# RWKV scan stage: moving part of the projection-weight high/low split from GpSimd to ScalarE

A Trainium2 kernel in raw Bass, reviewed for correctness before it was run.

## The reference

~~~python
import math
import jax, jax.numpy as jnp
from jax import lax
import numpy as np
D_MODEL = 1024
BATCH = 1
SEQ = 512
DEPTH = 2
CTX_LEN = 256
GRID_W = 64
HA = 8
DH_A = 64
DV_A = 2 * DH_A
D_A = HA * DV_A
ROPE_BASE = 10000.0
Q_BLOCK = 128
F_GROUPS = 4
F_GROUP_W = 128
D_F = F_GROUPS * F_GROUP_W
HC = 8
HS_C = 64
D_C = HC * HS_C
LORA_W = 64
LORA_A = 64
LORA_G = 128
D_CS = 2 * D_C + 2 * LORA_W + 2 * LORA_A
D_CO = D_C + LORA_G
N_BRANCH = 3
D_FF = 2816
CONV_W = 3
LN_EPS = 1e-5
GN_EPS = HS_C * 1e-5
HEAD_NORM_EPS = 1e-5
IN_GROUPS = (('q', HA * 2 * DH_A), ('k', HA * 2 * DH_A), ('v', D_A), ('f', D_F),
             ('cs', D_CS), ('co', D_CO), ('gate', N_BRANCH * D_MODEL))
D_IN = 2 * HA * 2 * DH_A + D_A + D_F + D_CS + D_CO + N_BRANCH * D_MODEL
kernel_name = 'hybrid_diffattn_fnet_rwkv7_prefix_block'
def _ln_plain(x):
    xf = x.astype(jnp.float32)
    mu = jnp.mean(xf, axis=-1, keepdims=True)
    var = jnp.mean(jnp.square(xf - mu), axis=-1, keepdims=True)
    return ((xf - mu) * lax.rsqrt(var + LN_EPS)).astype(x.dtype)
def _layernorm(x, g, b):
    return _ln_plain(x) * g + b
def _modulate(x, shift, scale):
    return _ln_plain(x) * (1.0 + scale) + shift
def _in_proj(h, w_in, names=None):
    out, off = {}, 0
    for name, width in IN_GROUPS:
        if names is None or name in names:
            out[name] = h @ w_in[:, off:off + width]
        off += width
    return out
def _shift_prev(x):
    return jnp.pad(x, ((0, 0), (1, 0), (0, 0)))[:, :-1]
def _shift_next(x):
    return jnp.pad(x, ((0, 0), (0, 1), (0, 0)))[:, 1:]
def _token_shift(p, mu):
    return p + mu[0] * (_shift_prev(p) - p) + mu[1] * (_shift_next(p) - p)
def _dwconv3(x, w, b):
    return w[0] * _shift_prev(x) + w[1] * x + w[2] * _shift_next(x) + b
def _rope_angles(n_tokens):
    rows = n_tokens // GRID_W
    row = jnp.repeat(jnp.arange(rows), GRID_W).astype(jnp.float32)
    col = jnp.tile(jnp.arange(GRID_W), rows).astype(jnp.float32)
    n_freq = DH_A // 4
    inv = ROPE_BASE ** (-jnp.arange(n_freq, dtype=jnp.float32) / n_freq)
    ang = jnp.stack([row[:, None] * inv, col[:, None] * inv], axis=1)
    return jnp.cos(ang), jnp.sin(ang)
def _apply_rope(x, cos, sin):
    sh = x.shape
    xr = x.reshape(sh[:-1] + (2, 2, DH_A // 4))
    x1, x2 = xr[..., 0, :], xr[..., 1, :]
    c = cos[None, :, None, None].astype(x.dtype)
    s = sin[None, :, None, None].astype(x.dtype)
    return jnp.stack([x1 * c - x2 * s, x2 * c + x1 * s], axis=-2).reshape(sh)
def _diff_attend(parts, lam):
    scale = DH_A ** -0.5
    s = jnp.concatenate([jnp.einsum('bqhcd,bkhcd->bhcqk', q, k).astype(jnp.float32) for q, k, _ in parts], axis=-1) * scale
    p = jax.nn.softmax(s, axis=-1)
    a = (p[:, :, 0] - lam * p[:, :, 1]).astype(parts[0][2].dtype)
    out, off = None, 0
    for _, k, v in parts:
        n = k.shape[1]
        t = jnp.einsum('bhqk,bkhe->bqhe', a[..., off:off + n], v)
        out = t if out is None else out + t
        off += n
    return out
def _latent_diff_attn(q, k, v, kc, vc, cos, sin, lam):
    B, T = q.shape[:2]
    qr = _apply_rope(q, cos, sin)
    kr = _apply_rope(k, cos, sin)
    nb = T // Q_BLOCK
    def to_blocks(t):
        return jnp.moveaxis(t.reshape((B, nb, Q_BLOCK) + t.shape[2:]), 1, 0)
    def blk(qs):
        q_rot, q_plain = qs
        return _diff_attend([(q_rot, kr, v), (q_plain, kc, vc)], lam)
    o = lax.map(blk, (to_blocks(qr), to_blocks(q)))
    return jnp.moveaxis(o, 0, 1).reshape((B, T) + o.shape[3:])
def _diff_out(o, subln_g, lam_init):
    B, T = o.shape[:2]
    of = o.astype(jnp.float32)
    of = of * lax.rsqrt(jnp.mean(jnp.square(of), axis=-1, keepdims=True) + HEAD_NORM_EPS) * subln_g * (1.0 - lam_init)
    return of.reshape(B, T, D_A).astype(o.dtype)
def _fourier(pf):
    B, T, _ = pf.shape
    z = jnp.fft.fftn(pf.astype(jnp.float32).reshape(B, T, F_GROUPS, F_GROUP_W), axes=(1, 3), norm='ortho')
    return z.real.reshape(B, T, D_F).astype(pf.dtype)
def _heads(t):
    return t.reshape(t.shape[:-1] + (HC, HS_C))
def _l2norm_heads(t):
    th = _heads(t).astype(jnp.float32)
    th = th / jnp.maximum(jnp.sqrt(jnp.sum(jnp.square(th), axis=-1, keepdims=True)), 1e-12)
    return th.reshape(t.shape).astype(t.dtype)
def _two(t):
    return jnp.broadcast_to(t, (2,) + t.shape)
def _dir_stack(t):
    return _heads(jnp.stack([t[0], jnp.flip(t[1], axis=1)]))
def _wkv_scan(decay, kd, v, kk, b, s0, r=None):
    xs = [decay, kd, v, kk, b] + ([r] if r is not None else [])
    xs = tuple(jnp.moveaxis(t.astype(jnp.float32), 2, 0) for t in xs)
    def step(s, inp):
        w_t, k_t, v_t, kk_t, b_t = inp[:5]
        sk = jnp.einsum('dbhvk,dbhk->dbhv', s, kk_t)
        s = s * w_t[..., None, :] - sk[..., None] * b_t[..., None, :] + v_t[..., None] * k_t[..., None, :]
        y = jnp.einsum('dbhvk,dbhk->dbhv', s, inp[5]) if len(inp) == 6 else None
        return s, y
    s_fin, y = lax.scan(step, s0.astype(jnp.float32), xs)
    return s_fin, (None if y is None else jnp.moveaxis(y, 0, 2))
def _rwkv_state_inputs(cs, lp):
    B, T, _ = cs.shape
    k, v, wd, ad = jnp.split(cs, [D_C, 2 * D_C, 2 * D_C + 2 * LORA_W], axis=-1)
    wd = wd.reshape(B, T, 2, LORA_W)
    ad = ad.reshape(B, T, 2, LORA_A)
    wlog = -jax.nn.softplus(-(lp['w0'][:, None, None, :] + jnp.einsum('btdr,drc->dbtc', jnp.tanh(wd), lp['w2'])).astype(jnp.float32)) - 0.5
    decay = jnp.exp(-jnp.exp(wlog))
    a = jax.nn.sigmoid(lp['a0'][:, None, None, :] + jnp.einsum('btdr,drc->dbtc', ad, lp['a2']))
    kk = _l2norm_heads(k * lp['k_k'])
    kd = k * (1.0 + (a - 1.0) * lp['k_a'])
    b = kk * a
    return v, decay, kd, kk, b
def _rwkv_branch(cs, co, s0, lp, want_out):
    B, T, _ = cs.shape
    v, decay, kd, kk, b = _rwkv_state_inputs(cs, lp)
    scan_in = [_dir_stack(t) for t in (decay, kd, _two(v), _two(kk), b)]
    if not want_out:
        s_fin, _ = _wkv_scan(*scan_in, s0)
        return s_fin, None
    r, gd = jnp.split(co, [D_C], axis=-1)
    s_fin, y = _wkv_scan(*scan_in, s0, r=_dir_stack(_two(r)))
    y = y[0] + jnp.flip(y[1], axis=1)
    mu = jnp.mean(y, axis=-1, keepdims=True)
    var = jnp.mean(jnp.square(y - mu), axis=-1, keepdims=True)
    yn = (y - mu) * lax.rsqrt(var + GN_EPS) * _heads(lp['ln_w']) + _heads(lp['ln_b'])
    bonus = jnp.sum(_heads(r)[None] * _heads(kd) * lp['r_k'], axis=(0, -1))[..., None] * _heads(v)
    g = jax.nn.sigmoid(gd) @ lp['g2']
    return s_fin, (yn.astype(v.dtype) + bonus).reshape(B, T, D_C) * g
def _merge(gate_pre, o_a, o_f, o_c, lp):
    g = jax.nn.sigmoid(gate_pre).reshape(gate_pre.shape[:-1] + (N_BRANCH, D_MODEL))
    y = g[..., 0, :] * (o_a @ lp['w_pa']) + g[..., 1, :] * (o_f @ lp['w_pf']) + g[..., 2, :] * (o_c @ lp['w_pc'])
    return y @ lp['w_o']
def _ctx_mixer(hc, lp, lam, lam_init, want_out):
    B, L, _ = hc.shape
    P = _in_proj(hc, lp['w_in'], None if want_out else ('k', 'v', 'cs'))
    k = P['k'].reshape(B, L, HA, 2, DH_A)
    v = P['v'].reshape(B, L, HA, DV_A)
    cs = _token_shift(P['cs'], lp['mu'][:, :D_CS])
    s0 = jnp.zeros((2, B, HC, HS_C, HS_C), jnp.float32)
    if not want_out:
        s_fin, _ = _rwkv_branch(cs, None, s0, lp, False)
        return (k, v, s_fin), None
    co = _token_shift(P['co'], lp['mu'][:, D_CS:])
    s_fin, o_c = _rwkv_branch(cs, co, s0, lp, True)
    q = P['q'].reshape(B, L, HA, 2, DH_A)
    o_a = _diff_out(_diff_attend([(q, k, v)], lam), lp['subln'], lam_init)
    o_f = _fourier(P['f'])
    return (k, v, s_fin), _merge(P['gate'], o_a, o_f, o_c, lp)
def _latent_mixer(h, lp, lam, lam_init, cache, cos, sin):
    kc, vc, s_ctx = cache
    B, T, _ = h.shape
    P = _in_proj(h, lp['w_in'])
    q = P['q'].reshape(B, T, HA, 2, DH_A)
    k = P['k'].reshape(B, T, HA, 2, DH_A)
    v = P['v'].reshape(B, T, HA, DV_A)
    o_a = _diff_out(_latent_diff_attn(q, k, v, kc, vc, cos, sin, lam), lp['subln'], lam_init)
    o_f = _fourier(P['f'])
    cs = _token_shift(P['cs'], lp['mu'][:, :D_CS])
    co = _token_shift(P['co'], lp['mu'][:, D_CS:])
    _, o_c = _rwkv_branch(cs, co, s_ctx, lp, True)
    return _merge(P['gate'], o_a, o_f, o_c, lp)
def _conv_ffn(h, lp):
    u, g = jnp.split(h @ lp['ffn_up'], 2, axis=-1)
    g = _dwconv3(g, lp['ffn_conv'], lp['ffn_conv_b'])
    return (jax.nn.gelu(g, approximate=False) * u) @ lp['ffn_down']
def setup_inputs(seed: int = 0) -> dict:
    key = jax.random.key(seed)
    ks = iter(jax.random.split(key, 40))
    f32 = jnp.float32
    L, D = DEPTH, D_MODEL
    beta = (8.0 * DEPTH) ** -0.25
    def nrm(shape, scale):
        return scale * jax.random.normal(next(ks), shape, f32)
    def unif(shape, lo, hi):
        return jax.random.uniform(next(ks), shape, f32, lo, hi)
    return {
        'x': nrm((BATCH, SEQ, D), 1.0),
        'c': nrm((BATCH, D), 1.0),
        'ctx': nrm((BATCH, CTX_LEN, D), 1.0),
        'c_ctx': nrm((D,), 1.0),
        'ada_w': nrm((L, D, 6 * D), 0.5 * D ** -0.5),
        'ada_b': nrm((L, 6 * D), 0.01),
        'w_in': nrm((L, D, D_IN), D ** -0.5),
        'lam_qk': nrm((L, 4, DH_A), 0.1),
        'subln_g': 1.0 + nrm((L, DV_A), 0.02),
        'tshift_mu': unif((L, 2, D_CS + D_CO), 0.0, 0.5),
        'rw_w0': unif((L, 2, D_C), -5.0, 0.0),
        'rw_w2': nrm((L, 2, LORA_W, D_C), 0.5 * LORA_W ** -0.5),
        'rw_a0': nrm((L, 2, D_C), 0.5),
        'rw_a2': nrm((L, 2, LORA_A, D_C), 0.5 * LORA_A ** -0.5),
        'rw_g2': nrm((L, LORA_G, D_C), LORA_G ** -0.5),
        'rw_kk': 1.0 + nrm((L, D_C), 0.1),
        'rw_ka': 1.0 + nrm((L, D_C), 0.1),
        'rw_rk': nrm((L, HC, HS_C), 0.1),
        'rw_lnw': 1.0 + nrm((L, D_C), 0.02),
        'rw_lnb': nrm((L, D_C), 0.02),
        'w_pa': nrm((L, D_A, D), D_A ** -0.5),
        'w_pf': nrm((L, D_F, D), D_F ** -0.5),
        'w_pc': nrm((L, D_C, D), D_C ** -0.5),
        'w_o': nrm((L, D, D), beta * D ** -0.5),
        'ln1_g': 1.0 + nrm((L, D), 0.02),
        'ln1_b': nrm((L, D), 0.02),
        'ffn_up': nrm((L, D, 2 * D_FF), D ** -0.5),
        'ffn_conv': nrm((L, CONV_W, D_FF), CONV_W ** -0.5),
        'ffn_conv_b': nrm((L, D_FF), 0.02),
        'ffn_down': nrm((L, D_FF, D), beta * D_FF ** -0.5),
        'ln2_g': 1.0 + nrm((L, D), 0.02),
        'ln2_b': nrm((L, D), 0.02),
    }
def reference(x, c, ctx, c_ctx, ada_w, ada_b, w_in, lam_qk, subln_g, tshift_mu,
              rw_w0, rw_w2, rw_a0, rw_a2, rw_g2, rw_kk, rw_ka, rw_rk, rw_lnw, rw_lnb,
              w_pa, w_pf, w_pc, w_o, ln1_g, ln1_b, ffn_up, ffn_conv, ffn_conv_b, ffn_down,
              ln2_g, ln2_b):
    alpha = (2.0 * DEPTH) ** 0.25
    cos, sin = _rope_angles(x.shape[1])
    xc = ctx
    for i in range(DEPTH):
        last = i == DEPTH - 1
        lam_init = 0.8 - 0.6 * math.exp(-0.3 * i)
        lq = lam_qk[i].astype(jnp.float32)
        lam = jnp.exp(jnp.sum(lq[0] * lq[1])) - jnp.exp(jnp.sum(lq[2] * lq[3])) + lam_init
        lp = {'w_in': w_in[i], 'subln': subln_g[i], 'mu': tshift_mu[i],
              'w0': rw_w0[i], 'w2': rw_w2[i], 'a0': rw_a0[i], 'a2': rw_a2[i], 'g2': rw_g2[i],
              'k_k': rw_kk[i], 'k_a': rw_ka[i], 'r_k': rw_rk[i], 'ln_w': rw_lnw[i], 'ln_b': rw_lnb[i],
              'w_pa': w_pa[i], 'w_pf': w_pf[i], 'w_pc': w_pc[i], 'w_o': w_o[i],
              'ffn_up': ffn_up[i], 'ffn_conv': ffn_conv[i], 'ffn_conv_b': ffn_conv_b[i], 'ffn_down': ffn_down[i]}
        mod = [m[:, None, :] for m in jnp.split(jax.nn.silu(c) @ ada_w[i] + ada_b[i], 6, axis=-1)]
        mod_c = jnp.split(jax.nn.silu(c_ctx) @ ada_w[i] + ada_b[i], 6, axis=-1)
        cache, ctx_mix = _ctx_mixer(_modulate(xc, mod_c[0], mod_c[1]), lp, lam, lam_init, not last)
        lat_mix = _latent_mixer(_modulate(x, mod[0], mod[1]), lp, lam, lam_init, cache, cos, sin)
        x = _layernorm(alpha * x + mod[2] * lat_mix, ln1_g[i], ln1_b[i])
        x = _layernorm(alpha * x + mod[5] * _conv_ffn(_modulate(x, mod[3], mod[4]), lp), ln2_g[i], ln2_b[i])
        if not last:
            xc = _layernorm(alpha * xc + mod_c[2] * ctx_mix, ln1_g[i], ln1_b[i])
            xc = _layernorm(alpha * xc + mod_c[5] * _conv_ffn(_modulate(xc, mod_c[3], mod_c[4]), lp), ln2_g[i], ln2_b[i])
    return x
_drawn_inputs = setup_inputs
def setup_inputs(seed=0):
    import zlib
    import numpy as np
    out = dict(_drawn_inputs(seed))
    spreads = {}
    factors = {'ctx': 3.386,
     'ada_b': 8.0,
     'lam_qk': 8.0,
     'subln_g': 43.045,
     'rw_w2': 8.0,
     'rw_a0': 6.398,
     'rw_a2': 7.756,
     'rw_kk': 8.0,
     'rw_ka': 6.442,
     'rw_rk': 3.454,
     'rw_lnw': 64.0,
     'rw_lnb': 52.939,
     'ffn_conv_b': 21.412}
    for name, (base, spread) in spreads.items():
        noise = np.random.default_rng([zlib.crc32(name.encode()), seed]).standard_normal(out[name].shape)
        drawn = base * np.exp(spread * noise) if base else spread * noise
        out[name] = __import__('jax').numpy.asarray(drawn.astype(out[name].dtype))
    for name, factor in factors.items():
        out[name] = (out[name] * factor).astype(out[name].dtype)
    return out
~~~

## The kernel before

This version passed the check below.

Parts that the change does not touch are left out, as marked.

~~~python
import math
from contextlib import ExitStack, contextmanager
import numpy as np
import concourse.bass as bass
from concourse import mybir
F32 = mybir.dt.float32
I32 = mybir.dt.int32
F32R = mybir.dt.float32r
ALU = mybir.AluOpType
ACT = mybir.ActivationFunctionType
AX = mybir.AxisListType
P = 128
D_MODEL, SEQ, CTX_LEN, DEPTH, GRID_W = 1024, 512, 256, 2, 64
TOK = SEQ + CTX_LEN
KT = D_MODEL // P
LT, CT = SEQ // P, CTX_LEN // P
NT = LT + CT
HA, DH_A, DV = 8, 64, 128
F_GROUPS, F_GROUP_W = 4, 128
D_F = F_GROUPS * F_GROUP_W
HC, HS_C = 8, 64
D_C = HC * HS_C
CTILES = D_C // P
LORA_G = 128
D_CS = 2 * D_C + 4 * 64
D_CO = D_C + LORA_G
D_FF = 2816
FT = D_FF // P
LN_EPS, GN_EPS, HEAD_EPS = 1e-5, HS_C * 1e-5, 1e-5
ALPHA = (2.0 * DEPTH) ** 0.25
DECAY = math.exp(-0.5)
OFF_Q, OFF_K, OFF_V = 0, D_MODEL, 2 * D_MODEL
OFF_F = 3 * D_MODEL
OFF_C = OFF_F + D_F
OFF_G = OFF_C + D_CS + D_CO
C = 64
GCOL = CTILES * P
PA = dict(ada_b=0, mu0=48, mu1=63, w0=78, a0=86, kk=94, ka=98, rk=102, lnw=106, lnb=110, subln=114, end=115)
PB = dict(conv=0, conv_b=3 * FT, c=4 * FT, c_ctx=4 * FT + KT, end=4 * FT + 2 * KT)
R_K, R_V, R_W, R_A, R_R, R_G, R_KK, N_RAW = 0, 4, 8, 9, 10, 14, 15, 19
J_V, J_F, J_G, J_Q, J_K, N_PROJ = 0, 8, 12, 36, 44, 52
FILLERS = (((J_V, OFF_V, 4), (J_F, OFF_F, 2), (J_G, OFF_G, 2)),
           ((J_Q, OFF_Q, 2), (J_K, OFF_K, 2), (J_G + 4, OFF_G + 4 * P, 5)))
LEVELS = (1, 2, 4, 8, 16, 32)
# ... lines 45 to 79 left out
def stage(nc, done=None):
    sems = {}
    def sem(name):
        if name not in sems:
            sems[name] = nc.alloc_semaphore(nc.get_next_instruction_name() + "_" + name)
# ... lines 85 to 95 left out
def program(nc, A, out):
    with ExitStack() as top:
        def sb(scope, name, shape, dt=F32):
            return scope.enter_context(nc.sbuf_tensor(nc.get_next_instruction_name() + "_" + name, shape, dt))
        ps = top.enter_context(nc.psum_tensor("ps", [P, 4096], F32))
        bank = lambda b, n=512, o=0: ps[:, b * 512 + o:b * 512 + o + n]
        x_keep = nc.dram_tensor("x_keep", [P, NT, D_MODEL], F32).ap()
        raw_d = nc.dram_tensor("raw_d", [P, N_RAW, TOK], F32).ap()
        sg_d = nc.dram_tensor("sg_d", [P, 2, 2, CTILES, TOK], F32).ap()
        rot_d = nc.dram_tensor("rot_d", [2 * HA, P, SEQ], F32).ap()
        y_d = nc.dram_tensor("y_d", [P, 2, CTILES, TOK], F32).ap()
        rk_d = nc.dram_tensor("rk_d", [P, 2, CTILES, TOK], F32).ap()
        TWIN = P
        pair_d = nc.dram_tensor("pair_d", [N_PROJ, TWIN + 16 + P, TOK], F32).ap()
# ... lines 110 to 161 left out
        with ExitStack() as sc, stage(nc) as (block, sem):
# ... lines 163 to 206 left out
            def _(pe):
                pe.wait_ge(sem("rows_in"), 16 * len(row_src))
                pe.wait_ge(sem("const_in"), 48)
                for i, src in enumerate(rows):
# ... lines 211 to 250 left out
        def load_weights(sp, sem, rings, n, src):
            n_raw = rings[0].shape[1]
            if n >= n_raw:
                sp.wait_ge(sem("w_lo"), n - n_raw + 1)
            sp.dma_start(rings[0][:, n % n_raw, 0:src.shape[1], :], src).then_inc(sem(f"w_in{n % n_raw}"), 16)
        def split_hi(act, sem, rings, n, kt=KT):
            n_raw, n_split = rings[0].shape[1], rings[1].shape[1]
            act.wait_ge(sem(f"w_in{n % n_raw}"), 16 * (n // n_raw + 1))
            if n >= n_split:
                act.wait_ge(sem("w_used"), n - n_split + 1)
            act.activation(rings[1][:, n % n_split, 0:kt, :], rings[0][:, n % n_raw, 0:kt, :], ACT.Copy).then_inc(sem("w_hi"), 1)
        def split_lo(eng, sem, rings, n, kt=KT):
            n_raw, n_split = rings[0].shape[1], rings[1].shape[1]
            eng.wait_ge(sem("w_hi"), n + 1)
            eng.tensor_tensor(rings[2][:, n % n_split, 0:kt, :], rings[0][:, n % n_raw, 0:kt, :],
                              rings[1][:, n % n_split, 0:kt, :].bitcast(F32), ALU.subtract).then_inc(sem("w_lo"), 1)
        def fm_product(pe, dst, w, a, ks, kt, widths):
            for k in ks:
                for i, (wi, ai) in enumerate(((0, 0), (0, 1), (1, 0))):
                    for at, n in widths:
                        m = pe.matmul(dst[:, at:at + n], w[wi][:, k, :], a[ai][:, k, at:at + n],
                                      start=k == 0 and i == 0, stop=k == kt - 1 and i == 2)
            return m
        def slot(rings, n):
            n_split = rings[1].shape[1]
            return rings[1][:, n % n_split], rings[2][:, n % n_split]
        def norm(sc, block, sem, l, i_shift, i_scale, nt, h, xn, hf, rings):
# ... lines 278 to 311 left out
            def _(pe):
                pe.wait_ge(sem("n_xn"), len(by_dve))
                pe.wait_ge(sem("n_xa"), len(by_act))
                for j in range(KT):
                    if j >= 3:
# ... lines 317 to 341 left out
        BOTH = ((0, SEQ), (SEQ, CTX_LEN))
        LAT = ((0, SEQ),)
        def rwkv_inputs(l, h, last):
            mains = (R_W, R_A, 0, 1, 2, 3, R_G, 10, 11, 12, 13, 4, 5, 6, 7)
            N = len(mains)
            LORA = {p: i for i, p in enumerate((*range(6, 14), *range(19, 27)))}
            SUMS = {p: t for t, p in enumerate(range(14, 18))}
            SPREAD = {p: t for t, p in enumerate((27, 28, 29, 30))}
            with ExitStack() as s2, stage(nc) as (block, sem):
# ... lines 351 to 362 left out
                norm(s2, block, sem, l, 0, 1, NT, h, xn, rv, rings)
                src = A["w_in"][l].rearrange("(k p) n -> p k n", p=P)
                p_of = lambda n: ps[:, (n % 2) * 1024:(n % 2) * 1024 + TOK]
                side = ps[:, 2048:2048 + TOK]
                ada = [(0, m, k) for m in (1, 2) for k in range(KT)] if l == 0 else []
                ring = sb(s2, "ada_w", [P, 3, 2048]) if ada else None
                seqs = lambda t: LAT if (last and t >= 10) else BOTH
                width = lambda t: sum(w for _, w in seqs(t))
                col = lambda name, t: pa[l][:, PA[name] + t:PA[name] + t + 1]
# ... lines 372 to 375 left out
                def _(sp):
# ... lines 377 to 416 left out
                    for i in range(3):
                        sp.wait_ge(sem(f"rv_out{i}"), 16 * len(range(7 + (i - 7) % 3, N, 3)))
                    for i in range(2):
                        sp.wait_ge(sem(f"lo_out{i}"), 64)
# ... lines 421 to 483 left out
                def _(act):
                    def beside(p):
                        if p in LORA:
                            i = LORA[p]
                            which, t, (at, n) = i // 8, i // 2 % 4, BOTH[i % 2]
                            act.wait_ge(sem("lora_mm"), i + 1)
                            if i >= 4 and i % 2 == 0:
                                act.wait_ge(sem(f"lo_out{i // 2 % 2}"), 16 * (i // 4))
                            for d in range(2):
# ... lines 493 to 498 left out
                    for n in range(N):
# ... lines 500 to 505 left out
                        w = width(mains[n])
                        act.activation(raw(n)[:, 0:w], p_of(n)[:, 0:w], ACT.Copy,
                                       scale=mu_own[l][:, mains[n]:mains[n] + 1]).then_inc(sem("own"), 1)
                        if n == 1:
# ... lines 510 to 517 left out
                        beside(2 * n + 1)
                        if ada and n == 8:
                            ada_copy(act, sem, 0, 6)
                    if ada:
# ... lines 522 to 527 left out
                def _(dve):
# ... lines 529 to 531 left out
                    for n in range(N):
# ... lines 533 to 540 left out
                        for i, (at, w) in enumerate(seqs(t)):
                            o, p = raw(n)[:, at:at + w], p_of(n)[:, at:at + w]
                            dve.wait_ge(sem(f"prev{i}"), n + 1 if i == 0 else sum(len(seqs(mains[j])) > 1 for j in range(n + 1)))
                            m = dve.scalar_tensor_tensor(o[:, 0:w - 1], p[:, 1:w], pa[l][:, PA["mu1"] + t:PA["mu1"] + t + 1],
                                                         o[:, 0:w - 1], ALU.mult, ALU.add)
                        m.then_inc(sem("shifted"), 1)
                        if n == 9:
# ... lines 548 to 550 left out
                            dve.reciprocal(inv[:, :], inv[:, :]).then_inc(sem("inv"), 1)
                        if n == 11 and ada:
                            ada_add(dve, sem, 0, 0, 1, 7)
                        if n == N - 2:
# ... lines 555 to 559 left out
        def rwkv_scan(l, s2, h, last):
            G = [P, GCOL]
# ... lines 562 to 565 left out
            S = [sb(s2, f"S{i}", G) for i in range(3)]
            PC = sb(s2, "PC", [P, 2, 2, 2, CTILES])
# ... lines 568 to 583 left out
            rs = ada_row
            w_src = A["w_in"][l].rearrange("(k p) n -> p k n", p=P)
            N_G = NT
            at = [(SEQ, SEQ + P), (SEQ + P, SEQ)] + [(g * P, SEQ - P - g * P) for g in range(LT)]
# ... lines 588 to 591 left out
            y_before = lambda g: 2 * sum(want[:g])
            slots = []
            for g in range(N_G):
                for j, c, per in FILLERS[0 if g < CT else 1]:
                    g0 = g if g < CT else g - CT
                    slots += [(j + g0 * per + i, c + (g0 * per + i) * P, LAT if last and j not in (J_V, J_K) else BOTH) for i in range(per)]
            pieces = [(s, w) for s, (_, _, widths) in enumerate(slots) for w in widths]
            ends = [sum(p <= s for p, _ in pieces) for s in range(len(slots))]
            parts = []
            for i, (s, w) in enumerate(pieces):
# ... lines 602 to 606 left out
            n_first = 8
            share = [(len(parts) - n_first) * (g + 1) // N_G - (len(parts) - n_first) * g // N_G for g in range(N_G)]
            span, first = {("first", 0): (0, n_first)}, n_first
            for g in range(N_G):
                for p in points:
                    n = wanted[:share[g]].count(p)
                    span[p, g] = (first, first + n)
                    first += n
            assert first == len(parts)
            slot_group = [min(g for g in range(N_G) if span["end", g][1] >= [n for n, q in enumerate(parts) if q[1] == s][-1] + 1)
                          for s in range(len(slots))]
            turned = [s for s, (j, _, _) in enumerate(slots) if J_Q <= j < N_PROJ]
            stores = [sum(2 if q in turned else 1 for q in range(s % 2, s + 1, 2)) for s in range(len(slots))]
            swapped = lambda j: pair_d[j, 16:16 + 2 * TWIN].rearrange("(w u z) t -> u w z t", w=2, z=32)[:, :, 0:16, 0:SEQ]
            chunk_of = lambda d, q: q if d == 0 else 1 - q
            HT = [(hh, t) for t in range(CTILES) for hh in range(2)]
# ... lines 623 to 627 left out
            with stage(nc) as (block, sem):
                @block.sync
                def _(sp):
                    def load(s):
                        c = slots[s][1]
                        load_weights(sp, sem, rings, s, w_src[:, :, c:c + P])
                    def inputs(g):
# ... lines 635 to 667 left out
                    def fetch(s):
                        n = turned.index(s)
                        sp.wait_ge(sem(f"stored{s % 2}"), 16 * stores[s])
                        if n:
                            sp.wait_ge(sem("rot_out"), 16 * n)
                        sp.dma_start(rr[:, :], proj_d[slots[s][0], :, 0:SEQ]).then_inc(sem("turn_in"), 16)
                        for u in range(4):
                            sp.dma_start(rs[32 * u:32 * u + 32, :], swapped(slots[s][0])[u]).then_inc(sem("swap_in"), 16)
                    def put_rotated(s):
                        sp.wait_ge(sem("rot"), turned.index(s) + 1)
                        sp.dma_start(rot_d[slots[s][0] - J_Q], rr[:, :]).then_inc(sem("rot_out"), 16)
                    g_now, n_in = 0, 0
                    for s, (j, _, widths) in enumerate(slots):
                        if s + 3 < len(slots):
                            load(s + 3)
                        w = sum(w for _, w in widths)
                        sp.wait_ge(sem("result"), ends[s])
                        sp.dma_start(proj_d[j, :, 0:w], res[:, s % 2, 0:w]).then_inc(sem(f"stored{s % 2}"), 16)
                        if s in turned:
                            sp.dma_start(pair_d[j, TWIN + 16:TWIN + 16 + P, 0:SEQ], res[:, s % 2, 0:SEQ]).then_inc(sem(f"stored{s % 2}"), 16)
                        if s - 2 in turned:
                            put_rotated(s - 2)
                        if s - 1 in turned:
                            fetch(s - 1)
                        if slot_group[s] == g_now:
                            n_in += 1
                        else:
                            g_now, n_in = slot_group[s], 1
                        if n_in == 1 and g_now:
                            if want[g_now - 1]:
                                put_y(g_now - 1)
                        if n_in == (4 if g_now == 0 else 2):
                            if want[g_now]:
                                put_rk(g_now)
                            if g_now + 1 < N_G:
                                inputs(g_now + 1)
                    put_y(N_G - 1)
                    sp.wait_ge(sem("rot_out"), 16 * len(turned))
                    for s in range(len(slots) - 2, len(slots)):
                        sp.wait_ge(sem(f"stored{s % 2}"), 16 * stores[s])
                    for d in range(2):
                        sp.wait_ge(sem(f"y_out{d}"), 16 * sum(want))
                        sp.wait_ge(sem(f"rk_out{d}"), 16 * sum(want))
                @block.gpsimd
                def _(pool):
                    def split(s):
                        pool.wait_ge(sem(f"w_in{s % 3}"), 16 * (s // 3 + 1))
                        pool.tensor_copy(rings[1][:, s % 2, :, :], rings[0][:, s % 3, :, :]).then_inc(sem("w_hi"), 1)
                        split_lo(pool, sem, rings, s)
                    def rotate(s):
                        n = turned.index(s)
                        if n == 0:
                            pool.wait_ge(sem("rope"), 16)
                        pool.wait_ge(sem("turn_in"), 16 * (n + 1))
                        pool.tensor_tensor(rr[:, :], rr[:, :], rope[:, 0, :], ALU.mult).then_inc(sem("rcos"), 1)
                        pool.wait_ge(sem("swap_in"), 64 * (n + 1))
                        pool.tensor_tensor(rs[:, :], rs[:, :], rope[:, 1, :], ALU.mult).then_inc(sem("rsin"), 1)
                        pool.wait_ge(sem("rcos"), n + 1)
                        pool.wait_ge(sem("rsin"), n + 1)
                        pool.tensor_tensor(rr[:, :], rs[:, :], rr[:, :], ALU.add).then_inc(sem("rot"), 1)
                    pool.memset(S[0][:, :], 0.0).then_inc(sem("zero"), 1)
                    split(0)
                    split(1)
                    for s in range(2, len(slots)):
                        pool.wait_ge(sem("piece"), ends[s - 2])
                        split(s)
                        if s - 3 in turned:
                            rotate(s - 3)
                @block.tensor
                def _(pe):
                    def fill(point, g):
                        for i, s, (c0, n_c), ks in parts[span[point, g][0]:span[point, g][1]]:
                            if ks[0] == 0:
                                pe.wait_ge(sem("w_lo"), s + 1)
                                if i >= 2:
                                    pe.wait_ge(sem("result"), i - 1)
                            whi, wlo = slot(rings, s)
                            for k in ks:
                                for v, (w, hv) in enumerate(((whi, h[0]), (whi, h[1]), (wlo, h[0]))):
                                    m = pe.matmul(bank(6 + i % 2, n_c), w[:, k, :], hv[:, k, c0:c0 + n_c],
                                                  start=k == 0 and v == 0, stop=k == KT - 1 and v == 2)
                            if ks[-1] == KT - 1:
                                m.then_inc(sem("piece"), 1)
                    fill("first", 0)
                    for g in range(N_G):
                        want_y, R = want[g], rI[g % 2]
                        for d in range(2):
                            pe.wait_ge(sem("fm"), before(n_fm, g, d) + n_fm[g])
                            if d:
                                pe.wait_ge(sem("tm"), 8 * g + 4)
                            elif g:
                                pe.wait_ge(sem("S"), 2 * g)
                                if want[g - 1]:
# ... lines 761 to 891 left out
                            if q == 0:
                                fill("S0", g)
                        if want_y:
                            for d in range(2):
                                for t in range(CTILES):
                                    for i in range(2):
                                        q = chunk_of(d, i)
                                        for hh in range(2):
                                            m = pe.matmul(ps[rows(hh), (4 + d) * 512 + tc(t, i):(4 + d) * 512 + tc(t, i) + C],
                                                          state_of(g, q)[rows(hh), (d * CTILES + t) * C:(d * CTILES + t + 1) * C],
                                                          R[d][rows(hh), tc(t, i):tc(t, i) + C], start=True, stop=True)
                                m.then_inc(sem("YRmm"), 1)
                            fill("S1", g)
                            for d in range(2):
                                if d:
                                    pe.wait_ge(sem("S"), 2 * g + 2)
                                out = lambda i, hh, t: ps[rows(hh), (2 * d + i) * 512 + t * C:(2 * d + i) * 512 + (t + 1) * C]
                                for t in range(CTILES):
                                    for i in range(2):
                                        for hh in range(2):
                                            c0 = hc(hh, t)
                                            pe.matmul(out(i, hh, t), Vtm[d][rows(i), tc(t, hh):tc(t, hh) + C], QK[d][rows(i), c0:c0 + C],
                                                      start=t == 0, stop=False, skip_group_check=True)
                                for t in range(CTILES):
                                    for i in range(2):
                                        q = chunk_of(d, i)
                                        for hh in range(2):
                                            c0 = hc(hh, t)
                                            m = pe.matmul(out(i, hh, t), U[q][rows(i), c0:c0 + C], QB[d][rows(i), c0:c0 + C],
                                                          start=False, stop=True, skip_group_check=True)
                                m.then_inc(sem("YUmm"), 1)
                        else:
                            fill("S1", g)
                        fill("end", g)
                @block.scalar
                def _(act):
                    def copy_pieces(g, *points):
                        for p in points:
                            for i, s, (c0, n_c), ks in parts[span[p, g][0]:span[p, g][1]]:
                                if ks[-1] == KT - 1:
                                    if s >= 2:
                                        act.wait_ge(sem(f"stored{s % 2}"), 16 * stores[s - 2])
                                    act.wait_ge(sem("piece"), i + 1)
                                    act.activation(res[:, s % 2, c0:c0 + n_c], bank(6 + i % 2, n_c), ACT.Copy,
                                                   scale=DH_A ** -0.5 if J_Q <= slots[s][0] < J_K else 1.0).then_inc(sem("result"), 1)
                    def decays(g, d):
                        n = 4 * (2 * g + d)
                        act.wait_ge(sem("sums"), 3 * (2 * g + d) + 3)
                        act.activation(Lx[:, :], Lx[:, :], ACT.Exp, scale=-DECAY).then_inc(sem("exp"), 1)
                        if g:
                            act.wait_ge(sem("pmm"), before(n_pr, g - 1, d) + n_pr[g - 1])
                        act.activation(EN[d][:, :], L[:, :], ACT.Exp, scale=DECAY).then_inc(sem("exp"), 1)
                        last_t = C - 1 if d == 0 else 0
                        for q in range(2):
                            i = chunk_of(d, q)
                            act.activation(PC[:, g % 2, q, d, :], g3(L[:, :])[:, :, i * C + last_t], ACT.Exp, scale=-DECAY)
                        act.activation(Lr[d][:, :], Lr[d][:, :], ACT.Exp, scale=-DECAY).then_inc(sem("exp"), 1)
                        act.wait_ge(sem("exp"), n + 3)
                        act.activation(L[:, :], L[:, :], ACT.Exp, scale=-DECAY).then_inc(sem("exp"), 1)
                    decays(0, 0)
                    decays(0, 1)
                    copy_pieces(0, "first")
                    for g in range(N_G):
                        for d in range(2):
                            for n_tm, (b, dst) in enumerate(((0, Kttm), (1, Btm), (2, Ktm), (3, Vtm))):
                                act.wait_ge(sem("tmm"), 8 * g + 4 * d + n_tm + 1)
                                act.activation(dst[d][:, :], bank(b), ACT.Copy).then_inc(sem("tm"), 1)
                            copy_pieces(g, f"prod{d}", f"turn{d}")
                        for n_lv in range(5):
                            for d in range(2):
                                act.wait_ge(sem(f"Ymm{d}"), 5 * g + n_lv + 1)
                                if n_lv:
                                    act.wait_ge(sem(f"offT{d}"), 5 * g + n_lv)
                                act.activation(side(Y[d][:, :], n_lv, d), side(bank(4 + d), n_lv, d), ACT.Copy).then_inc(sem(f"Y{d}"), 1)
                            copy_pieces(g, f"Y{n_lv}", f"off{n_lv}", f"offT{n_lv}")
                            if n_lv == 2 and g + 1 < N_G:
                                decays(g + 1, 0)
                        for d in range(2):
                            act.wait_ge(sem("MVmm"), 2 * g + d + 1)
                            act.activation(MV[d][:, :], bank(d), ACT.Copy).then_inc(sem("MV"), 1)
                        copy_pieces(g, "W1")
                        for d in range(2):
                            act.wait_ge(sem("W2mm"), 2 * g + d + 1)
                            for q in range(2):
                                r = rows(chunk_of(d, q))
                                act.activation(W2s[q][r, :], ps[r, (4 + d) * 512:(5 + d) * 512], ACT.Copy).then_inc(sem("W2"), 1)
                        if g + 1 < N_G:
                            decays(g + 1, 1)
                        copy_pieces(g, "W2", "U0", "S0", "U1")
                        if want[g]:
                            for d in range(2):
                                act.wait_ge(sem("YRmm"), y_before(g) + d + 1)
                                if y_before(g):
                                    act.wait_ge(sem(f"y_out{d}"), 8 * y_before(g))
                                act.activation(yo[d][:, :], bank(4 + d), ACT.Copy).then_inc(sem("YR"), 1)
                        copy_pieces(g, "S1", "end")
                @block.vector
                def _(dve):
# ... lines 990 to 1039 left out
                    for g in range(N_G):
# ... lines 1041 to 1088 left out
                        for q in range(2):
# ... lines 1090 to 1092 left out
                            else:
# ... lines 1094 to 1096 left out
                                else:
                                    dve.wait_ge(sem("S"), 2 * g)
                            if g and want[g - 1]:
                                dve.wait_ge(sem("YRmm"), y_before(g))
                            dve.tensor_tensor(S_n[:, :].rearrange("p (g v) -> p g v", v=C),
# ... lines 1102 to 1111 left out
                            dve.tensor_tensor(s_n, s_n, half(2), ALU.add).then_inc(sem("S"), 1)
                            if q == 0 and g + 1 < N_G:
                                scaled(g + 1, 1)
                        if want_y:
# ... lines 1116 to 1120 left out
        def attention(l, oa, last):
# ... lines 1122 to 1125 left out
            N = len(units)
# ... lines 1127 to 1131 left out
            with ExitStack() as so:
# ... lines 1133 to 1135 left out
                with ExitStack() as sc, stage(nc) as (block, sem):
# ... lines 1137 to 1142 left out
                    E = sb(sc, "E", [P, 3, 2, TOK])
# ... lines 1144 to 1160 left out
                    def _(pe):
# ... lines 1162 to 1189 left out
                        def turn(n, n_v):
# ... lines 1191 to 1193 left out
                            if n:
                                pe.wait_ge(sem("aT"), n)
                            for i in range(len(k_tiles(u))):
                                if i == 4 and n:
                                    pe.wait_ge(sem("o_read"), n)
                                m = pe.transpose(aT_ps(i * P, (i + 1) * P), E[:, n % 3, 1, i * P:(i + 1) * P], ident[:, :])
                            m.then_inc(sem("aT_mm"), 1)
                        def values(n, n_v):
# ... lines 1202 to 1207 left out
                            for i, kt in enumerate(kts):
                                m = pe.matmul(o_ps, at[:, n % 2, i * P:(i + 1) * P], vt[:, j % 2, kt, :],
                                              start=i == 0, stop=i == len(kts) - 1)
                            m.then_inc(sem("o"), 1)
                        scores(((0, 0),))
# ... lines 1213 to 1215 left out
                        for n, (j, u) in enumerate(units):
# ... lines 1217 to 1222 left out
                            turn(n, n_v)
                            if u == 1 and j + 1 < HA:
                                v_turn(j + 1, n + 1)
                                n_v += 1
                        values(N - 1, n_v)
                    @block.scalar
                    def _(act):
                        def v_copy(j):
                            act.wait_ge(sem("v_mm"), j + 1)
                            act.activation(vt[:, j % 2, :, :].rearrange("p t d -> p (t d)"), aT_ps(0, TOK), ACT.Copy).then_inc(sem("vt"), 1)
                        def soft(n, c):
                            w = n_keys(units[n][1])
                            if n >= 3 and c == 0:
                                act.wait_ge(sem("aT_mm"), n - 2)
                            act.wait_ge(sem(f"max{c}"), n + 1)
# ... lines 1238 to 1243 left out
                        for n, (j, u) in enumerate(units):
# ... lines 1245 to 1248 left out
                            if n >= 2:
                                act.wait_ge(sem("o"), n - 1)
                            act.activation(at[:, n % 2, 0:w], aT_ps(0, w), ACT.Copy).then_inc(sem("aT"), 1)
                            if n + 2 < N:
                                soft(n + 2, 0)
                            if u == 1 and j + 1 < HA:
                                v_copy(j + 1)
                    @block.gpsimd
# ... lines 1257 to 1266 left out
                    def _(dve):
                        def maximum(n, c):
                            w = n_keys(units[n][1])
                            if n >= 3 and c == 0:
                                dve.wait_ge(sem("exp1"), n - 2)
                            dve.wait_ge(sem(f"s{c}_mm"), n + 1)
# ... lines 1273 to 1293 left out
                        for n, (j, u) in enumerate(units):
# ... lines 1295 to 1299 left out
                            if n + 2 < N:
                                maximum(n + 2, 0)
                            if u == 2 and j:
                                square_sums(j - 1)
                        o_copy(N - 1)
                        square_sums(HA - 1)
                with ExitStack() as sc, stage(nc) as (block, sem):
# ... lines 1307 to 1329 left out
                    def _(act):
                        act.wait_ge(sem("ms"), 1)
                        act.activation(rr[:, :], rr[:, :], ACT.Sqrt).then_inc(sem("std"), 1)
                        for j in range(HA):
                            act.wait_ge(sem("oT"), j + 1)
                            act.activation(oa[:, j, 0:q_tok], p_of(j), ACT.Copy, scale=subln[l][:, :]).then_inc(sem("oa"), 1)
        def fourier(l, of, last):
            seqs = LAT if last else BOTH
            n_tok = SEQ if last else TOK
            nt = n_tok // P
            with ExitStack() as sc, stage(nc) as (block, sem):
# ... lines 1341 to 1352 left out
                def _(pe):
                    pe.wait_ge(sem("f"), 16)
                    pe.wait_ge(sem("dft"), 48)
                    for j in range(F_GROUPS):
                        for t in range(nt):
                            if j and t % 2 == 0:
                                pe.wait_ge(sem("z"), 3 * (j - 1) + t // 2 + 1 if nt == 6 else 2 * (j - 1) + t // 2 + 1)
                            m = pe.matmul(ps[:, 1024 + t * 256:1280 + t * 256], f[:, j, t * P:(t + 1) * P], dw[:, :],
# ... lines 1361 to 1383 left out
                def _(act):
                    for j in range(F_GROUPS):
                        act.wait_ge(sem("ofmm"), j + 1)
                        act.activation(of[:, j, 0:n_tok], ps[:, 3072:3072 + n_tok], ACT.Copy).then_inc(sem("of"), 1)
        def merge_pa(l, oa, oc, y, last):
            seqs = LAT if last else BOTH
            n_tok = SEQ if last else TOK
            MEAN = {4 * t: t for t in range(CTILES)}
            BONUS = {4 * t + 1: t for t in range(CTILES)}
            VAR = {4 * t + 2: t for t in range(CTILES)}
            GATE = {4 * t + 3: t for t in range(CTILES)}
            ADD = {4 * t + 5: t for t in range(CTILES)}
            with ExitStack() as sc, stage(nc) as (block, sem):
# ... lines 1397 to 1485 left out
                def _(act):
                    def beside(p):
# ... lines 1488 to 1498 left out
                        if p in GATE:
                            t = GATE[p]
                            act.wait_ge(sem("gate_mm"), t + 1)
                            if t >= 2:
                                act.wait_ge(sem("oc"), t - 1)
                            act.activation(gs[:, t % 2, 0:n_tok], pA, ACT.Copy).then_inc(sem("gs"), 1)
                            act.wait_ge(sem("yn"), t + 1)
                            act.activation(yc[:, t % 2, 0:n_tok], yc[:, t % 2, 0:n_tok], ACT.Identity, bias=col("lnb", t),
                                           scale=col("lnw", t)).then_inc(sem("yl"), 1)
                    split_hi(act, sem, rings, 0)
                    for k in range(HA):
                        act.activation(pair[0][:, k, 0:n_tok], oa[:, k, 0:n_tok], ACT.Copy).then_inc(sem("o_hi"), 1)
                    for j in range(KT):
                        if j + 1 < KT:
# ... lines 1513 to 1585 left out
        def merge(l, b, w_name, o, kt, y, last):
            seqs = LAT if last else BOTH
            n_tok = SEQ if last else TOK
            with ExitStack() as sc, stage(nc) as (block, sem):
# ... lines 1590 to 1615 left out
                def _(act):
                    split_hi(act, sem, rings, 0, kt)
                    for k in range(kt):
                        act.activation(pair[0][:, k, 0:n_tok], o[:, k, 0:n_tok], ACT.Copy).then_inc(sem("o_hi"), 1)
                    for j in range(KT):
                        if j + 1 < KT:
# ... lines 1622 to 1741 left out
        def ffn(l, hf, h, last):
# ... lines 1743 to 1745 left out
            with ExitStack() as s2, stage(nc) as (block, sem):
# ... lines 1747 to 1773 left out
                def _(act):
                    def own(j):
                        act.wait_ge(sem("w_used"), 2 * j + 1)
                        if j >= 2:
                            act.wait_ge(sem("hf"), j - 1)
                        act.activation(cv[:, j % 2, 0:n_tok], p_of(2 * j), ACT.Copy, scale=tap(1, j)).then_inc(sem("own"), 1)
                    for s in range(1, 3):
                        split_hi(act, sem, rings, s)
# ... lines 1782 to 1814 left out
        def ffn_down(l, hf, last):
            nt = LT if last else NT
            with ExitStack() as sc:
                gate = gate_rows(sc, l, 5, 1 if last else 2)
                with stage(nc) as (block, sem):
                    KG, SL = 2, 8
# ... lines 1821 to 1825 left out
                    NG = FT // KG
# ... lines 1827 to 1832 left out
                    def _(sp):
                        sp.dma_start(lg[:, :], A["ln2_g"][l].partition_broadcast(P)).then_inc(sem("ln"), 16)
                        sp.dma_start(lb[:, :], A["ln2_b"][l].partition_broadcast(P)).then_inc(sem("ln"), 16)
                        for n in range(2):
                            for g in range(NG):
                                i = n * NG + g
                                if i >= SL:
                                    sp.wait_ge(sem("w_used"), i - SL + 1)
                                sp.dma_start(ring[:, i % SL, :, :], src[g, :, :, n * 512:(n + 1) * 512]).then_inc(sem(f"w_in{i % SL}"), 16)
                                if ada:
                                    ada_load(sp, sem, ada_ring, i, ada[i])
# ... lines 1844 to 1846 left out
                    def _(pe):
                        for n in range(2):
                            for g in range(NG):
                                i = n * NG + g
                                pe.wait_ge(sem(f"w_in{i % SL}"), 16 * (i // SL + 1))
                                for t in range(nt):
                                    if n and g == 0:
# ... lines 1854 to 1945 left out
_INS = ["x", "c", "ctx", "c_ctx", "ada_w", "ada_b", "w_in", "lam_qk", "subln_g", "tshift_mu", "rw_w0", "rw_w2", "rw_a0",
        "rw_a2", "rw_g2", "rw_kk", "rw_ka", "rw_rk", "rw_lnw", "rw_lnb", "w_pa", "w_pf", "w_pc", "w_o", "ln1_g", "ln1_b",
        "ffn_up", "ffn_conv", "ffn_conv_b", "ffn_down", "ln2_g", "ln2_b"]
def kernel(**inputs):
# ... lines 1950 to 1955 left out
    for name, a in [(n, inputs[n]) for n in _INS] + list(tables().items()):
        a = _np.ascontiguousarray(a)
        arrays[f"in_{name}"] = a
        aps[name] = nc.dram_tensor(f"in_{name}", a.shape, _mybir.dt.from_np(a.dtype), kind="ExternalInput").ap()
    out = nc.dram_tensor("out_0", (1, SEQ, D_MODEL), _mybir.dt.float32, kind="ExternalOutput").ap()
# ... lines 1961 to 1964 left out
~~~

## The change

The scan stage streams 128-column weight slots through a three-deep raw ring and splits each slot into a rounded high part and a low remainder, so PE can fill its gaps with projection matmuls. GpSimd did both halves of the split as well as the rotary work. The change keeps the first two high parts on GpSimd. From slot 2 on, ScalarE makes the high copy right after it evacuates the last piece of the slot that held the same ring entry, which leaves GpSimd only the subtraction.

~~~diff
--- before.py
+++ after.py
@@ -710,10 +710,11 @@
                         sp.wait_ge(sem(f"rk_out{d}"), 16 * sum(want))
                 @block.gpsimd
                 def _(pool):
                     def split(s):
-                        pool.wait_ge(sem(f"w_in{s % 3}"), 16 * (s // 3 + 1))
-                        pool.tensor_copy(rings[1][:, s % 2, :, :], rings[0][:, s % 3, :, :]).then_inc(sem("w_hi"), 1)
+                        if s < 2:
+                            pool.wait_ge(sem(f"w_in{s % 3}"), 16 * (s // 3 + 1))
+                            pool.tensor_copy(rings[1][:, s % 2, :, :], rings[0][:, s % 3, :, :]).then_inc(sem("w_hi"), 1)
                         split_lo(pool, sem, rings, s)
                     def rotate(s):
                         n = turned.index(s)
                         if n == 0:
@@ -933,8 +934,11 @@
                                         act.wait_ge(sem(f"stored{s % 2}"), 16 * stores[s - 2])
                                     act.wait_ge(sem("piece"), i + 1)
                                     act.activation(res[:, s % 2, c0:c0 + n_c], bank(6 + i % 2, n_c), ACT.Copy,
                                                    scale=DH_A ** -0.5 if J_Q <= slots[s][0] < J_K else 1.0).then_inc(sem("result"), 1)
+                                    if i + 1 == ends[s] and s + 2 < len(slots):
+                                        act.wait_ge(sem(f"w_in{(s + 2) % 3}"), 16 * ((s + 2) // 3 + 1))
+                                        act.activation(rings[1][:, s % 2, :, :], rings[0][:, (s + 2) % 3, :, :], ACT.Copy).then_inc(sem("w_hi"), 1)
                     def decays(g, d):
                         n = 4 * (2 * g + d)
                         act.wait_ge(sem("sums"), 3 * (2 * g + d) + 3)
                         act.activation(Lx[:, :], Lx[:, :], ACT.Exp, scale=-DECAY).then_inc(sem("exp"), 1)
~~~

## The check

The check is the build for the chip, then a run in the instruction-level simulator with its race detector on. The run must end, and the outputs must be finite and agree with the reference within bounds. The ways it can end:

A. it passes
B. a data race: two accesses to the same memory (SBUF, PSUM or DRAM) that nothing orders, a PSUM bank conflict among them
C. a semaphore race: a wait that different increments can meet, or an increment or clear that is not ordered with a wait and can change what the wait sees
D. deadlock or hang: instructions wait on each other for ever, whether the build finds the cycle, the simulator stops, or the run times out
E. NaN or inf turns up in an output or on the way
F. wrong values: finite, but they differ from the reference by more than the check allows
G. a read of memory that was never written or still holds another tile's data, or an access out of bounds
H. the build refuses the kernel: no space, an operand or instruction that the hardware rules do not allow, or a check of the builder such as low-precision accumulation
I. the chip stops the program with an error

## The review, before the run

**Ring entry `rings[1][:, s % 2]`.** ScalarE now overwrites it for slot s+2.
- Earlier readers are PE (slot s) and GpSimd's `split_lo(s)`.
- ScalarE has passed `act.wait_ge(sem("piece"), i + 1)` with `i + 1 == ends[s]`, so PE's matmuls on slot s are complete.
- PE passed `pe.wait_ge(sem("w_lo"), s + 1)` before those matmuls, so `split_lo(s)` is also behind ScalarE. Safe.

**Raw ring `rings[0]`.**
- GpSimd no longer waits on `w_in` for s >= 2, but ScalarE does, and `split_lo` waits `w_hi >= s + 1`. The chain is transitive, as with `split_hi`/`split_lo` elsewhere.
- Reload of the entry waits on `w_lo`, which follows both readers. Safe.

**`rings[2]`.** GpSimd still waits `piece >= ends[s - 2]` before writing. Safe.

**Counts.** GpSimd gives two `w_hi` increments. ScalarE gives one per slot with `s + 2 < len(slots)`, so the total is `len(slots)`. The condition `i + 1 == ends[s]` holds once per slot, because its pieces are contiguous.

**Numerics.** `ACT.Copy` into the split ring is the operation `split_hi` already uses. Shapes match, and no space is added.

**Deadlock.**
- ScalarE now blocks at the end of slot s on `w_in` of slot s+2. That load is issued at the top of SP's iteration s-1.
- SP must therefore finish iteration s-2, including any `put_y`, `put_rk` and `inputs(g_now + 1)`.
- `put_y(g_now - 1)` needs ScalarE work from the previous group, already done.
- `put_rotated(s - 4)` needs `rotate(s - 4)`, which GpSimd runs after `split(s - 1)`, whose high part ScalarE has already made.
- `inputs(g + 1)` was already needed by `decays(g + 1, 0)` at `n_lv == 2`. Its own waits are not shown, so a small risk remains.
- PE gets `result` before ScalarE's new wait, so evacuation of slot s is not held back.

**Semaphore `w_hi`, the least trusted place.** It now has two producers. The question is whether ScalarE's first increment (slot 2) is ordered after GpSimd's second (slot 1).

GpSimd's order is:
1. copy(0), `w_hi` +1
2. lo(0), `w_lo` = 1
3. wait `w_in1`
4. copy(1), `w_hi` +1
5. wait `w_hi >= 2`
6. lo(1)

PE needs only `w_lo >= 1` for slot 0. Slot 0 is a `J_V` slot over `BOTH`, so it has two pieces and `ends[0] = 2`. PE's wait for `w_lo >= 2` belongs to slot 1 and comes after both `piece` increments.

ScalarE then sees `piece >= 2` and `w_in2 >= 16`, copies slot 2 and increments `w_hi`. Nothing in that chain includes copy(1):
- `piece` leads back only to lo(0).
- `w_in2` leads back only to SP's load.
- The `sums` waits in `decays(0, ·)` appear to come from VectorE. GpSimd's only other visible early signal, `zero`, precedes copy(0).

So `w_hi` can reach 2 through {copy(0), ScalarE's slot 2} as well as {copy(0), copy(1)}. In the first case `split_lo(1)`'s wait no longer proves copy(1) finished. Being earlier on GpSimd's own queue does not prove it either: `rotate` waits on `rcos` and `rsin` for its own results.

Likely timing favours copy(1), because ScalarE runs the decays and a whole slot of matmuls first. A detector that works by ordering should still object. Elsewhere the kernel gives each producer its own counter, for example `n_xn` and `n_xa`.

Later waits are unambiguous. ScalarE's slot-3 copy follows `piece >= ends[1]`, which follows `w_lo >= 2` and so copy(1). One ambiguous wait is enough.

Chances: A 24%, B 4%, C 62%, D 7%, E 0.5%, F 1%, G 0.5%, H 0.5%, I 0.5%.
Forecast: C.

## The result

The version failed with a semaphore race.

~~~text
SemaphoreRace: Activation (I-11586) increments semaphore 135:I-2538_w_hi from 2 to 3 and is not ordered after Pool (I-2544)'s wait for it >= 2, which can be met by Pool (I-2542) (incremented it to 2) and also by this update: on hardware the wait may pass after either.
~~~

## The repair

A later version passed the same check. Against the failing version:

~~~diff
--- before.py
+++ after.py
@@ -930,18 +930,19 @@
                         for p in points:
                             for i, s, (c0, n_c), ks in parts[span[p, g][0]:span[p, g][1]]:
                                 if ks[-1] == KT - 1:
                                     if s >= 2:
                                         act.wait_ge(sem(f"stored{s % 2}"), 16 * stores[s - 2])
                                     act.wait_ge(sem("piece"), i + 1)
                                     act.activation(res[:, s % 2, c0:c0 + n_c], bank(6 + i % 2, n_c), ACT.Copy,
                                                    scale=DH_A ** -0.5 if J_Q <= slots[s][0] < J_K else 1.0).then_inc(sem("result"), 1)
                                     if i + 1 == ends[s] and s + 2 < len(slots):
+                                        act.wait_ge(sem("w_lo"), s + 2)
                                         act.wait_ge(sem(f"w_in{(s + 2) % 3}"), 16 * ((s + 2) // 3 + 1))
                                         act.activation(rings[1][:, s % 2, :, :], rings[0][:, (s + 2) % 3, :, :], ACT.Copy).then_inc(sem("w_hi"), 1)
                     def decays(g, d):
                         n = 4 * (2 * g + d)
                         act.wait_ge(sem("sums"), 3 * (2 * g + d) + 3)
                         act.activation(Lx[:, :], Lx[:, :], ACT.Exp, scale=-DECAY).then_inc(sem("exp"), 1)
                         if g:
                             act.wait_ge(sem("pmm"), before(n_pr, g - 1, d) + n_pr[g - 1])
                         act.activation(EN[d][:, :], L[:, :], ACT.Exp, scale=DECAY).then_inc(sem("exp"), 1)
~~~

## Why

**The fault.** After the change, two engines increment one counter, `w_hi`. GpSimd does so for slots 0 and 1:

`pool.tensor_copy(rings[1][:, s % 2, :, :], rings[0][:, s % 3, :, :]).then_inc(sem("w_hi"), 1)`

ScalarE does so from slot 2 on, with the new `act.activation(rings[1][:, s % 2, :, :], ...).then_inc(sem("w_hi"), 1)`. In the code shown, the only reader of the count is GpSimd's `split_lo`, through `eng.wait_ge(sem("w_hi"), n + 1)`. That wait proves that the high part of slot n is finished only if the first n + 1 increments come from slots 0 to n.

**Matching the message.**
- GpSimd increments `w_hi` only twice in this stage, so the update "to 2" (I-2542) is the copy of slot 1.
- The wait for 2 (I-2544) is the one in `split_lo` for slot 1.
- The update from 2 to 3 (I-11586) is ScalarE's first, made for slot 2 when slot 0's last piece has been evacuated.

**Why they are unordered.**
1. ScalarE's increment needs `piece >= 2` (slot 0 has two pieces, so `ends[0]` is 2) and `w_in2 >= 16`.
2. The two `piece` increments come from PE, whose `fill` waits only for `w_lo >= 1` before the two pieces of slot 0.
3. `w_lo = 1` comes from `split_lo` of slot 0, which stands before the slot 1 copy on GpSimd.
4. `w_in2` comes from a load that does not depend on the slot 1 copy.

No visible step includes the slot 1 copy or the wait that follows it, and the tool found no other path. The count can therefore reach 2 through the copies of slots 0 and 1, or through the copy of slot 0 and ScalarE's copy of slot 2. In the simulated run the GpSimd update came first, since ScalarE moved the count from 2 to 3. The objection is to the missing order, not to a wrong value seen.

The earlier version passed because one engine made every increment and every wait. The copy for slot s + 1 always stood after the wait for slot s in GpSimd's program order.

**The repair.** It adds one line before ScalarE's copy: `act.wait_ge(sem("w_lo"), s + 2)`. For s = 0 this needs `w_lo >= 2`. In the code shown, only GpSimd's `split_lo` increments `w_lo`, so that value means the subtraction of slot 1 has completed and its wait for `w_hi >= 2` has passed. ScalarE's first increment can then no longer help to meet that wait. This is a real ordering and not only a way to quiet the checker.

For later slots the same line puts each ScalarE increment behind the preceding `split_lo`. From slot 2 on only ScalarE increments `w_hi`, so the order in which that engine completes its copies probably suffices there. A version with the wait at s = 0 only is not run.

The ring indices, the `w_in` waits and the condition `i + 1 == ends[s]` are unchanged by the repair and have no part in the fault. A separate counter for ScalarE's copies should also remove the double meaning; not run.

**Not settled.** One report is printed, so whether a later wait would also have been reported is unknown. What the added wait costs ScalarE in time is not shown; GpSimd may run a `rotate` between two splits.

## On a chip

Harm is possible but not shown. If slot 1's load landed after slot 2's load and after slot 0's pieces, GpSimd's wait could pass while its own copy of slot 1 was still writing, and the low part could be formed from stale bytes. The Trainium skill's "GPSIMD Engine Reference" reports stale reads only where another Q7 core wrote the partitions; here each core reads its own, a case that page does not settle.

## The review in hindsight

The review forecast C and named the counter, the two increments and the wait that the tool then reported. The deciding step was to trace ScalarE's first increment backwards to its sources: "`piece` leads back only to lo(0)" and "`w_in2` leads back only to SP's load". Counting `ends[0] = 2` and setting it against PE's `w_lo` wait for slot 0 showed that slot 1's copy was on no visible path. It also rightly put likely timing aside in favour of proven order.

One argument is thinner than its conclusion. "Later waits are unambiguous" is supported by showing that the slot 3 copy follows copy(1). That covers the wait for 2, but not whether the slot 3 increment can meet the wait for 3 in place of slot 2's. The missing reason is that both of those increments come from ScalarE, in its own order. No run contradicts the claim.

## What to carry to other kernels

When work moves from one engine to another, list every increment of its completion semaphore and check whether one count now has two producers. At the handover, trace the new producer's first increment back and ask whether it is ordered after the last wait that the old producer's increments were meant to satisfy. Correct totals and likely timing do not settle this. Here the repair supplied the missing order with a wait by the new producer on `w_lo`, a counter that one engine raises after the old wait.
